# A change to a kernel

A Trainium2 kernel in raw Bass. Each change is traced through the code before it is run; then its result is given, and at the end why.

## The inputs

From the reference program:

~~~python
D_MODEL = 1024
BATCH = 1
SEQ = 256
DEPTH = 1
N_BRANCH = 4
BRANCH_W = D_MODEL // 4
POOL_WINDOWS = (2, 4, 8, 16)
POOL_GROUPS = len(POOL_WINDOWS)
POOL_GW = BRANCH_W // POOL_GROUPS
SG_HEADS = 4
SG_CHUNK = 128
SG_HD = BRANCH_W // SG_HEADS
CONV_WIDTH = 31
ATT_HEADS = 4
ATT_HD = BRANCH_W // ATT_HEADS
ATT_BLOCK = 128
COL_SIZES = (
    BRANCH_W,
    2 * BRANCH_W,
    2 * BRANCH_W,
    BRANCH_W,
    BRANCH_W,
    BRANCH_W,
    ATT_HEADS,
    N_BRANCH * D_MODEL,
)
COL_TOTAL = int(sum(COL_SIZES))
COL_SPLITS = tuple(int(i) for i in np.cumsum(COL_SIZES)[:-1])
N_EXPERTS = 64
TOP_K = 6
N_GROUPS = 8
TOPK_GROUPS = 4
EXPERT_FF = 256
SHARED_FF = 256
ROUTE_SCALE = 2.5
MOE_CHUNK = 128
EPS = 1e-6
N_MOD = 6
kernel_name = "hybrid_pool_sgmlp_conformer_fox_moe_adaln"
_drawn_inputs = setup_inputs
def setup_inputs(seed: int = 0) -> dict:
    key = jax.random.key(seed)
    ks = jax.random.split(key, 32)
    f32 = jnp.float32
    n = lambda i, shape: jax.random.normal(ks[i], shape, dtype=f32)
    L, D, E = DEPTH, D_MODEL, N_EXPERTS
    return {
        "x": n(0, (BATCH, SEQ, D)),
        "c": n(1, (BATCH, D)),
        "w_in": n(2, (L, D, COL_TOTAL)) * D ** -0.5,
        "b_f": 3.0 + 0.5 * n(3, (L, ATT_HEADS)),
        "pool_w": n(4, (L, POOL_GROUPS, POOL_GW, POOL_GW)) * POOL_GW ** -0.5,
        "pool_scale": 1.0 + 0.1 * n(5, (L, BRANCH_W)),
        "sg_ln_g": 1.0 + 0.1 * n(6, (L, BRANCH_W)),
        "sg_ln_b": 0.02 * n(7, (L, BRANCH_W)),
        "sg_w": n(8, (L, SG_HEADS, SG_CHUNK, SG_CHUNK)) * (0.5 * SG_CHUNK ** -0.5),
        "sg_b": 1.0 + 0.1 * n(9, (L, SG_HEADS, SG_CHUNK)),
        "conv_w": n(10, (L, CONV_WIDTH, BRANCH_W)) * CONV_WIDTH ** -0.5,
        "conv_b": 0.02 * n(11, (L, BRANCH_W)),
        "conv_ln_g": 1.0 + 0.1 * n(12, (L, BRANCH_W)),
        "conv_ln_b": 0.02 * n(13, (L, BRANCH_W)),
        "w_branch": n(14, (L, N_BRANCH, BRANCH_W, D)) * BRANCH_W ** -0.5,
        "w_out": n(15, (L, D, D)) * D ** -0.5,
        "mix_norm_g": 1.0 + 0.1 * n(16, (L, D)),
        "ffn_norm_g": 1.0 + 0.1 * n(17, (L, D)),
        "ada_w": n(18, (L, D, N_MOD * D)) * (0.5 * D ** -0.5),
        "ada_b": 0.02 * n(19, (L, N_MOD * D)),
        "router_w": n(20, (L, D, E)) * D ** -0.5,
        "router_bias": 0.01 * n(21, (L, E)),
        "exp_w1": n(22, (L, E, D, EXPERT_FF)) * D ** -0.5,
        "exp_w3": n(23, (L, E, D, EXPERT_FF)) * D ** -0.5,
        "exp_w2": n(24, (L, E, EXPERT_FF, D)) * EXPERT_FF ** -0.5,
        "shared_w1": n(25, (L, D, SHARED_FF)) * D ** -0.5,
        "shared_w3": n(26, (L, D, SHARED_FF)) * D ** -0.5,
        "shared_w2": n(27, (L, SHARED_FF, D)) * SHARED_FF ** -0.5,
        "final_norm_g": 1.0 + 0.1 * n(28, (D,)),
    }
def setup_inputs(seed=0):
    import zlib
    import numpy as np
    out = dict(_drawn_inputs(seed))
    spreads = {}
    factors = {'sg_ln_g': 3.095, 'sg_ln_b': 26.535, 'conv_b': 3.527, 'conv_ln_b': 3.761}
    for name, (base, spread) in spreads.items():
        noise = np.random.default_rng([zlib.crc32(name.encode()), seed]).standard_normal(out[name].shape)
        drawn = base * np.exp(spread * noise) if base else spread * noise
        out[name] = __import__('jax').numpy.asarray(drawn.astype(out[name].dtype))
    for name, factor in factors.items():
        out[name] = (out[name] * factor).astype(out[name].dtype)
    return out
~~~

## The kernel

This version passes the check below. Parts that the changes do not touch are left out, as marked.

~~~python
from contextlib import ExitStack
import concourse.bass as bass
from concourse import mybir
F32 = mybir.dt.float32
I32 = mybir.dt.int32
F32R = mybir.dt.float32r
ALU = mybir.AluOpType
ACT = mybir.ActivationFunctionType
AX = mybir.AxisListType.X
P = 128
D = 1024
T = 256
TB = T // P
KD = D // P
# ... lines 15 to 19 left out
E = 64
# ... lines 21 to 26 left out
PAIRS = E // 2
MAX_PASS = P // CAP
# ... lines 29 to 34 left out
STEPS = PAIRS // RING_PAIRS
GROUP = 4
BODY_PAIRS = 2 * GROUP
BODIES = PAIRS // BODY_PAIRS
SPLIT = BODIES // 2
SPAN = GROUP * P
# ... lines 41 to 44 left out
AHEAD = 2
N_GATE = 16
# ... lines 47 to 49 left out
def unit_plan():
    units = [("ada", i) for i in range(8)] + [("mix", i) for i in range(8)]
    for g in range(N_GATE):
# ... lines 53 to 82 left out
def decoder_layer(nc, a, out):
    with ExitStack() as ctx:
# ... lines 85 to 109 left out
        h2_hT = sb("h2_hT", [P, 4 * D])
        hT = h2_hT[:, 2 * D:].rearrange("p (k t) -> p k t", k=KD)
        xg = h2_hT[:, :].rearrange("p (m k s) -> p m k s", m=GROUP, k=KD)
# ... lines 113 to 149 left out
        h2 = reg2[:, :].rearrange("p (b d) -> p b d", b=TB)
# ... lines 151 to 187 left out
        take = sb("take", [P, 2, GROUP, TB, 2 * CAP], F32R)
        give = sb("give", [P, 2, P], F32R)
# ... lines 190 to 192 left out
        h_part = [sb(f"h_part{i}", [P, TB, KD, P], F32R) for i in range(2)]
        y_part = [sb(f"y_part{i}", [P, D], F32R) for i in range(2)]
        hid_s = router[:, :, :].rearrange("p k e -> p (k e)").rearrange("p (t f) -> p t f", t=TB)
        sc_T = turned[:, 0, :, :]
        def gathered_at(parity, m, k):
            return xg[:, k // 2, k % 2 * GROUP + m, :] if parity else xg[:, m, k % 2 * GROUP + k // 2, :]
        def gathered_row(parity, k):
            return xg[:, k // 2, k % 2 * GROUP:(k % 2 + 1) * GROUP, :] if parity else xg[:, :, k % 2 * GROUP + k // 2, :]
# ... lines 201 to 212 left out
        bank = [ctx.enter_context(nc.psum_tensor(f"bank{i}", [P, 512], F32)) for i in range(8)]
        B_UNIT = [0, 1]
        B_CAST = [3, 3, 3, 3, 3, 3, 3, 2]
        B_OUT = [0, 1, 2, 3]
        B_GATH, B_HID, B_Y = 4, 5, [6, 7]
        B_FIRST = [6, 3]
        B_SCORE = [0, 1]
        B_SHARED = [7, 4]
        landed = [sem(f"landed{s}") for s in range(SLOTS)]
        w13_landed = [sem(f"w13_landed{r}") for r in range(RING_PAIRS)]
        w2_landed = [sem(f"w2_landed{r}") for r in range(RING_PAIRS)]
        w13_used = [sem(f"w13_used{r}") for r in range(RING_PAIRS)]
        w2_used = [sem(f"w2_used{r}") for r in range(RING_PAIRS)]
        names = """x_in const_in par_in misc_in late_in bias_in v_step a_step p_step
            final_in c_sig c_rep x_sq x_var x_rstd xn_done xT_done ada_done ada_read col_done acc_step ac_done h_done
            unit_done f_done f_read exp_f cum_done cum_rows  conv_done
            q_done k_done tv_done sigv_done v_var v_rstd vn_done tu_done sigu_done
            sgw_done sg_done sg_y pooled_done pool_mm pool_y zero_done
            csum_done conv_c cvar_done conv_var conv_rstd conv_n conv_sig conv_y
            logits_done logit_done exp_done prob_done pT_done pT_read av_done av_y
# ... lines 233 to 239 stand in the diff
        def cn(name, lo=0, hi=None):
            at = C_AT[name]
            return const[:, at + lo:at + (CONST[name] if hi is None else hi)]
        def pr(name, lo=0, hi=None):
            at = P_AT[name]
            return par[:, at + lo:at + (PARAM[name] if hi is None else hi)]
        ident = cn("ident")
        def unit(u):
            return ring[:, SLOT[u], :]
        def linker(eng, s):
            count = [0]
# ... lines 251 to 277 left out
        def _(sp):
# ... lines 279 to 295 left out
            def load_step(use, it):
                for r in range(RING_PAIRS):
                    sp.wait_ge(w13_used[r], use)
# ... lines 299 to 301 left out
                    sp.wait_ge(w2_used[r], use)
# ... lines 303 to 312 left out
            with sp.Fori(1, STEPS - 1) as it:
                load_step(it, it)
            sp.wait_ge(S["npass_done"], 1)
            passes = sp.value_load(n_pass[0:1, 0:1], min_val=1, max_val=MAX_PASS)
            with sp.Fori(STEPS - 1, passes * STEPS) as use:
                load_step(use, use % STEPS)
            for k in range(4):
                sp.wait_ge(S["fin_done"], k + 1)
                tb, hf = k // 2, k % 2
                sp.dma_start(out[0, tb * P:(tb + 1) * P, hf * 512:(hf + 1) * 512],
                             h2[:, tb, hf * 512:(hf + 1) * 512]).then_inc(S["stored"], 16)
            sp.wait_ge(S["stored"], 64)
        @block.gpsimd
        def _(pool):
# ... lines 327 to 340 left out
            pool.wait_ge(S["xT_done"], 2 * KD)
            fill(qa[HD:KA, :, :], 1.0, 5)
            fill(ka[HD:KA, :, :], 1.0, 6)
            pool.wait_ge(S["sg_y"], 1)
            pool.wait_ge(S["pool_mm"], 1)
            pool.dma_start(shared_w2, a["shared_w2"][0].rearrange("(p j) d -> p (j d)", j=2)).then_inc(S["sw2_in"], 16)
            pool.wait_ge(S["pT_done"], HEADS)
            pool.wait_ge(S["av_done"], 1)
            for dst, v in ((gate_m, 2), (scale_b, 4), (shift_f, 3), (gate_f, 5)):
                pool.dma_start(dst, a["ada_bp"][0:1, v * D:(v + 1) * D].partition_broadcast(P)).then_inc(S["bias_in"], 16)
            pool.dma_start(scale_f, a["ffn_norm_g"][0:1, :].partition_broadcast(P)).then_inc(S["bias_in"], 16)
# ... lines 352 to 360 stand in the diff
            act.dma_start(par[:, :], a["par"]).then_inc(S["par_in"], 16)
            act.dma_start(const[:, 0:C_EARLY], a["const"][:, 0:C_EARLY]).then_inc(S["const_in"], 16)
            act.wait_ge(S["par_in"], 16)
            act.activation(csig[:, :], pr("c"), ACT.Sigmoid).then_inc(S["c_sig"], 1)
            act.wait_ge(S["x_in"], 16)
            for tb in range(TB):
                link(act.activation(junk[:, :], x_sb[:, tb, :], ACT.Square, accum_out=ssq[:, tb:tb + 1]))
            act.activation(ssq[:, 2:4], ssq[:, 0:2], ACT.Copy, scale=1.0 / D).then_inc(S["x_sq"], 1)
            act.wait_ge(S["x_var"], 1)
            act.activation(rstd[:, 2:4], rstd[:, 0:2], ACT.Sqrt).then_inc(S["x_rstd"], 1)
            for i in range(4):
                act.wait_ge(S["ada_done"], 2 * i + 2)
                act.activation(part[:, i, :], bank[i][:, :], ACT.Copy).then_inc(S["ada_read"], 1)
# ... lines 374 to 388 left out
            for h in range(HEADS):
                lo = 64 * (h % 2)
                ins = act.activation(qa[0:HD, h, :], ub(2)[lo:lo + HD, (h // 2) * T:(h // 2 + 1) * T], ACT.Copy,
# ... lines 392 to 397 left out
            for h in range(HEADS):
                lo = 64 * (h % 2)
                ins = act.activation(ka[0:HD, h, :], ub(3)[lo:lo + HD, (h // 2) * T:(h // 2 + 1) * T], ACT.Copy)
# ... lines 401 to 405 left out
            act.activation(v_sb[:, :, :].rearrange("p b c -> p (b c)"), ub(4)[:, :], ACT.Copy)\
# ... lines 407 to 414 left out
            def probs_turned(h):
                act.wait_ge(S["pT_done"], h + 1)
                act.activation(probT[:, h, :], bank[4 + h][:, 0:384], ACT.Copy).then_inc(S["pT_read"], 1)
# ... lines 418 to 420 left out
            act.activation(zv[:, :, :].rearrange("p b c -> p (b c)"), ub(5)[:, :], ACT.Copy)\
# ... lines 422 to 425 left out
            act.activation(zu[:, :, :].rearrange("p b c -> p (b c)"), ub(6)[:, :], ACT.Copy)\
# ... lines 427 to 430 left out
            act.activation(zp[:, :, PP:PP + T], ub(7)[:, :].rearrange("p (j t) -> p j t", j=2), ACT.Copy)\
# ... lines 432 to 441 left out
            act.activation(y[:, 3, :, :].rearrange("p j t -> p (j t)"), bank[4][:, :], ACT.Copy).then_inc(S["av_y"], 1)
            for g in range(N_GATE):
# ... lines 444 to 460 left out
            def h2_turned(tb):
                for q in range(2):
                    act.wait_ge(S["h2T_done"], 2 * tb + q + 1)
                    act.activation(hT[:, 4 * q:4 * q + 4, tb * P:(tb + 1) * P],
                                   bank[OUT_BANK[2 * tb + q]][:, :].rearrange("p (k t) -> p k t", k=4), ACT.Copy)\
                       .then_inc(S["h2T_read"], 1)
            def leading(tb):
                act.activation(h_part[0][:, tb, :, :], h2[:, tb, :].rearrange("p (q k) -> p k q", k=KD), ACT.Copy)\
                   .then_inc(S["part_done"], 1)
            def score_halves(tb):
                act.wait_ge(S["sc_half"], tb + 1)
                act.activation(sc_T[:, tb, 0:P], bank[B_SCORE[tb]][:, 0:P], ACT.Copy).then_inc(S["sc_read"], 1)
            def scores(tb):
                act.wait_ge(S["sc_mm"], tb + 1)
                act.activation(score[:, tb, :], bank[B_SCORE[tb]][:, P:P + E], ACT.Sigmoid).then_inc(S["score_done"], 1)
            square_2(0)
            square_2(1)
            root_2(0)
            square_2(2)
# ... lines 480 to 487 stand in the diff
            scores(1)
            leading(1)
            def shared_sigmoid(tb):
                act.wait_ge(S["sh_done"], tb + 1)
# ... lines 492 to 500 stand in the diff
                    n = use * BODY_PAIRS + m
                    r, step = m % 2, use * (BODY_PAIRS // 2) + m // 2
                    def copy_gathered(q):
                        act.wait_ge(S["gathered"], 2 * n + (KD + 1 + q))
                        act.activation(gathered_row(1 - m // GROUP, 2 * (m % GROUP) + q),
                                       bank[B_GATH][:, :].rearrange("p (m s) -> p m s", m=GROUP), ACT.Copy)\
                           .then_inc(S["gath_read"], 1)
                    act.wait_ge(w13_used[r], step + 1)
                    act.activation(sg1[:, :], bank[B_HID][:, 0:FF], ACT.Sigmoid).then_inc(S["sig1_done"], 1)
                    act.wait_ge(S["slot_gated"], 4 * n + 4)
                    act.activation(give[:, r, :], bank[B_Y[0]][:, 0:P], ACT.Copy)\
                       .then_inc(S["give_read"], 1)
                    copy_gathered(0)
                    act.wait_ge(S["turn_done"], n + 1)
                    act.activation(turned[:, r, :, :].rearrange("p k s -> p (k s)"), bank[B_HID][:, 0:2 * P], ACT.Copy)\
                       .then_inc(S["turn_read"], 1)
                    copy_gathered(1)
                    act.wait_ge(S["y0_done"], n + 1)
                    act.activation(y_part[0][:, 0:512], bank[B_Y[0]][:, :], ACT.Copy).then_inc(S["y_top"], 1)
                    act.wait_ge(w2_used[r], step + 1)
                    act.activation(y_part[0][:, 512:D], bank[B_Y[1]][:, :], ACT.Copy).then_inc(S["y_top"], 1)
            with act.Fori(0, SPLIT) as use:
                body(use)
            act.wait_ge(S["sh_T"], 1)
            act.activation(hidT_s[:, :, :, :].rearrange("p b j t -> p (b j t)"), bank[B_GATH][:, :], ACT.Copy)\
               .then_inc(S["sh_TT"], 1)
            act.wait_ge(S["npass_done"], 1)
            passes = act.value_load(n_pass[0:1, 0:1], min_val=1, max_val=MAX_PASS)
            with act.Fori(SPLIT, passes * BODIES) as use:
                body(use)
            for tb in range(TB):
                for k in (2 * tb, 2 * tb + 1):
                    cols = slice((k % 2) * 512, (k % 2 + 1) * 512)
                    act.wait_ge(S["x3_done"], k + 1)
                    act.activation(h2[:, tb, cols], x_sb[:, tb, cols], ACT.Square, accum_out=ssq[:, k:k + 1])\
# ... lines 536 to 539 left out
        def _(dve):
# ... lines 541 to 582 left out
            link(dve.scalar_tensor_tensor(out=fz[:, 2, :], in0=fz[:, 0, :], scalar=0.0, in1=fz[:, 1, :],
                                          op0=ALU.min, op1=ALU.subtract))
# ... lines 585 to 589 left out
            def conv_taps(first, last):
                for i in range(first, last):
# ... lines 592 to 601 left out
            def accumulate(i):
                m, half = i // 2, i % 2
                u = ("ada", N_EARLY + i)
                w = unit(u).rearrange("p (k n) -> p k n", k=4)
                acc = part2[:, m % 2, :]
                dve.wait_ge(landed[SLOT[u]], 16 * (FILLS[u] + 1))
                if half == 0 and m >= 2:
                    dve.wait_ge(S["cast_done"], m - 1)
                for q in range(4):
                    at = cact[:, 4 * half + q:4 * half + q + 1]
                    if half or q:
                        dve.wait_ge(S["acc_step"], 4 * i + q)
                        ins = dve.scalar_tensor_tensor(out=acc, in0=w[:, q, :], scalar=at, in1=acc, op0=ALU.mult, op1=ALU.add)
                    else:
                        ins = dve.tensor_scalar(acc, w[:, q, :], at, None, ALU.mult)
                    ins.then_inc(S["acc_step"], 1)
                dve.wait_ge(S["acc_step"], 4 * i + 4)
                dve.sem_inc(S["acc_done"], 1)
# ... lines 620 to 673 left out
            dve.tensor_tensor(pooled[:, :, :], pooled[:, :, :], zp[:, :, PP:], ALU.subtract).then_inc(S["pooled_done"], 1)
            dve.wait_ge(S["v_rstd"], 1)
            for tb in range(TB):
                link(dve.tensor_scalar(zv[:, tb, :], zv[:, tb, :], mv[:, tb, 0:1], rstd[:, 14 + tb:15 + tb],
                                       ALU.subtract, ALU.mult))
# ... lines 679 to 690 left out
            def conv_norm_1():
                dve.wait_ge(S["csum_done"], 1)
                link(dve.tensor_scalar(mean_c[:, :], bank[7][:, 0:T], 1.0 / BW, None, ALU.mult))
                for j in range(2):
                    link(dve.tensor_tensor(conv[:, j, :], conv[:, j, :], mean_c[:, :], ALU.subtract))
# ... lines 696 to 712 left out
            def cast_out(m):
# ... lines 714 to 723 left out
                ins.then_inc(S["cast_read"], 1)
            conv_norm_1()
            accumulate(0)
            conv_norm_2()
            accumulate(1)
            dve.wait_ge(S["conv_rstd"], 1)
            for j in range(2):
                link(dve.tensor_tensor(conv[:, j, :], conv[:, j, :], mean_c[:, :], ALU.mult))
                dve.tensor_scalar(conv[:, j, :], conv[:, j, :], pr("conv_g", j, j + 1), pr("conv_beta", j, j + 1),
                                  ALU.mult, ALU.add).then_inc(S["conv_n"], 1)
            dve.wait_ge(S["conv_sig"], 1)
            dve.tensor_tensor(y[:, 2, :, :], conv[:, :, :], sq_c[:, :, :], ALU.mult).then_inc(S["conv_y"], 1)
            for g in range(N_GATE):
# ... lines 737 to 744 stand in the diff
                dve.wait_ge(S["out_mm"], k + 1)
                if k == 0:
                    dve.wait_ge(S["cast_read"], 6)
                if k:
                    dve.wait_ge(S["x2_done"], k)
                link(dve.tensor_tensor(gb[:, :], bank[OUT_BANK[k]][:, :], gate_m[:, cols], ALU.mult))
                dve.tensor_tensor(x_sb[:, tb, cols], x_sb[:, tb, cols], gb[:, :], ALU.add).then_inc(S["x2_done"], 1)
                dve.wait_ge(S["x2_done"], k + 1)
                link(dve.tensor_tensor(h2[:, tb, cols], x_sb[:, tb, cols], scale_f[:, cols], ALU.mult))
            def norm_2(tb):
                dve.wait_ge(S["x2_sq"], 2 * tb + 2)
                link(dve.tensor_scalar(rstd[:, 4 + tb:5 + tb], ssq[:, 4 + 2 * tb:5 + 2 * tb], ssq[:, 5 + 2 * tb:6 + 2 * tb], EPS,
                                       ALU.add, ALU.add))
                dve.reciprocal(rstd[:, 4 + tb:5 + tb], rstd[:, 4 + tb:5 + tb]).then_inc(S["x2_var"], 1)
                dve.wait_ge(S["x2_rstd"], tb + 1)
                dve.scalar_tensor_tensor(out=h2[:, tb, :], in0=h2[:, tb, :], scalar=rstd[:, 6 + tb:7 + tb],
                                         in1=shift_f[:, :], op0=ALU.mult, op1=ALU.add).then_inc(S["h2_done"], 1)
            def trailing(tb):
                dve.wait_ge(S["part_done"], tb + 1)
                dve.tensor_tensor(h_part[1][:, tb, :, :], h2[:, tb, :].rearrange("p (q k) -> p k q", k=KD),
                                  h_part[0][:, tb, :, :], ALU.subtract).then_inc(S["rest_done"], 1)
            residual_2(0)
            residual_2(1)
            norm_2(0)
            residual_2(2)
            trailing(0)
            residual_2(3)
            norm_2(1)
            def pick(tb, vals, n, k, m_gt, m_eq, m_pre):
                link(dve.max(top8[:, tb, :], vals))
                kth = top8[:, tb, k - 1:k].to_broadcast([P, n])
                link(dve.tensor_tensor(m_gt, vals, kth, ALU.is_gt))
                link(dve.tensor_tensor(m_eq, vals, kth, ALU.is_equal))
                link(dve.tensor_reduce(need[:, tb:tb + 1], m_gt, AX, ALU.add))
                link(dve.tensor_scalar(need[:, tb:tb + 1], need[:, tb:tb + 1], -1.0, float(k), ALU.mult, ALU.add))
                link(dve.tensor_tensor_scan(m_pre, cn("ones", 0, n), m_eq, 0.0, ALU.mult, ALU.add))
                link(dve.scalar_tensor_tensor(out=m_eq, in0=m_pre, scalar=need[:, tb:tb + 1], in1=m_eq,
                                              op0=ALU.is_le, op1=ALU.mult))
                return dve.tensor_tensor(m_gt, m_gt, m_eq, ALU.add)
            def route(tb):
# ... lines 785 to 798 left out
            def place(tb):
# ... lines 800 to 804 left out
                for m in range(GROUP):
                    pp = pos[:, tb, 2 * m:2 * m + 2].unsqueeze(2).to_broadcast([P, 2, CAP])
                    dve.tensor_tensor(take[:, 0, m, tb, :].rearrange("p (e s) -> p e s", e=2), iota, pp, ALU.is_equal)\
                       .then_inc(S["take_built"], 1)
# ... lines 809 to 814 left out
            def build(m, first, before):
                sl = slice(first, first + 2) if isinstance(first, int) else bass.ds(first, 2)
                if not isinstance(first, int):
                    dve.wait_ge(S["pos_next"], before)
                pp = pos[:, :, sl].unsqueeze(3).to_broadcast([P, TB, 2, CAP])
                dve.tensor_tensor(take[:, m // GROUP, m % GROUP, :, :].rearrange("p t (e s) -> p t e s", e=2), iota_2, pp,
                                  ALU.is_equal).then_inc(S["take_built"], 2)
                dve.wait_ge(S["take_built"], before * 2 + 2)
                dve.tensor_scalar(pos[:, :, sl], pos[:, :, sl], -float(CAP), None, ALU.add).then_inc(S["pos_next"], 1)
            def pair_gates(r, first):
                sl = slice(first, first + 2) if isinstance(first, int) else bass.ds(first, 2)
                dve.tensor_copy(turner[:, r, P:P + 8].rearrange("p (t i e) -> p t i e", t=TB, i=2), gate_parts[:, :, :, sl])\
                   .then_inc(S["pair_gates"], 1)
            def shared_product(tb):
                dve.wait_ge(S["sh_sig"], tb + 1)
                link(dve.tensor_tensor(hid_s[:, tb, :], hid_s[:, tb, :], bank[B_SHARED[tb]][:, 0:FF], ALU.mult))
                dve.tensor_tensor(hid_s[:, tb, :], hid_s[:, tb, :], bank[B_SHARED[tb]][:, FF:2 * FF], ALU.mult)\
                   .then_inc(S["sh_hid"], 1)
            dve.wait_ge(S["late_in"], 32)
            route(0)
            route(1)
            place(0)
# ... lines 837 to 849 stand in the diff
            link(dve.tensor_scalar(wsum[:, :], wsum[:, :], ROUTE_SCALE, None, ALU.mult))
            link(dve.tensor_tensor(gates[:, :, 0:E], gt[:, :, :], wsum[:, :].unsqueeze(2).to_broadcast([P, TB, E]), ALU.mult))
            link(dve.tensor_copy(gate_parts[:, :, 0, :], gates[:, :, :]))
            link(dve.tensor_tensor(gate_parts[:, :, 1, :], gates[:, :, :], gate_parts[:, :, 0, :], ALU.subtract))
# ... lines 854 to 859 stand in the diff
                    n = use * BODY_PAIRS + m
                    r = m % 2
                    dve.wait_ge(S["sig1_done"], n + 1)
                    dve.tensor_tensor(th[:, :], sg1[:, :], bank[B_HID][:, 0:FF], ALU.mult).then_inc(S["th_done"], 1)
                    dve.wait_ge(S["gate_mm"], n + 1)
                    for tb in range(TB):
                        for e in range(2):
                            q, at = slice(CAP * (2 * tb + e), CAP * (2 * tb + e + 1)), P + 4 * tb + e
                            dve.tensor_reduce(slot_gate[q, r:r + 1], bank[B_Y[0]][q, at:at + 3:2], AX, ALU.add)\
                               .then_inc(S["slot_gated"], 1)
                    dve.wait_ge(S["th_done"], n + 1)
                    dve.wait_ge(S["slot_gated"], 4 * n + 4)
                    dve.scalar_tensor_tensor(out=hid[:, :], in0=th[:, :], scalar=slot_gate[:, r:r + 1],
                                             in1=bank[B_HID][:, FF:2 * FF], op0=ALU.mult, op1=ALU.mult)\
                       .then_inc(S["hid_done"], 1)
                    dve.wait_ge(S["turn_done"], n + 1)
                    first = (use + 1) % BODIES * (2 * BODY_PAIRS) + 2 * m
                    build(m, first, n + BODY_PAIRS)
                    pair_gates(r, use % BODIES * (2 * BODY_PAIRS) + 2 * (m + 2) if m < BODY_PAIRS - 2 else first - 2 * (BODY_PAIRS - 2))
                    for hf in range(2):
                        cols = slice(hf * 512, (hf + 1) * 512)
                        dve.wait_ge(S["y_top"], 2 * n + (hf + 1))
                        dve.tensor_tensor(y_part[1][:, cols], bank[B_Y[hf]][:, :], y_part[0][:, cols], ALU.subtract)\
                           .then_inc(S["y_split"], 1)
            with dve.Fori(0, SPLIT) as use:
                body(use)
            dve.wait_ge(S["npass_done"], 1)
            passes = dve.value_load(n_pass[0:1, 0:1], min_val=1, max_val=MAX_PASS)
            with dve.Fori(SPLIT, passes * BODIES) as use:
                body(use)
            dve.wait_ge(S["final_in"], 16)
            for tb in range(TB):
                for k in (2 * tb, 2 * tb + 1):
                    cols = slice((k % 2) * 512, (k % 2 + 1) * 512)
                    dve.wait_ge(S["sum_done"], k % 2 + 1)
                    if k == 0:
                        dve.wait_ge(S["cast_read"], 8)
                    if k:
                        dve.wait_ge(S["x3_done"], k)
                    link(dve.tensor_tensor(gb2, bank[B_OUT[k]][:, :], gate_f[:, cols], ALU.mult))
# ... lines 900 to 905 left out
                for hf in range(2):
                    cols = slice(hf * 512, (hf + 1) * 512)
                    dve.scalar_tensor_tensor(out=h2[:, tb, cols], in0=x_sb[:, tb, cols], scalar=rstd[:, 10 + tb:11 + tb],
                                             in1=final_g[:, cols], op0=ALU.mult, op1=ALU.mult).then_inc(S["fin_done"], 1)
        @block.tensor
        def _(pe):
            def mm(o, lhsT, rhs, start=True, stop=True):
                return pe.matmul(o, lhsT, rhs, start=start, stop=stop, skip_group_check=True)
# ... lines 914 to 916 left out
            def ada(i):
# ... lines 918 to 920 left out
                for q in range(4):
                    ins = mm(bank[i // 2][32 * q:32 * q + 32, :], crep[:, 4 * (i % 2) + q, :], w[:, q, :], i % 2 == 0, i % 2 == 1)
# ... lines 923 to 950 left out
            def channels(i, u):
                b, w = begin_unit(i, u)
                for m in range(2):
                    for k in range(KD):
                        ins = mm(b[:, m * T:(m + 1) * T], w[:, k, m * P:(m + 1) * P], hT[:, k, :], k == 0, k == KD - 1)
                ins.then_inc(S["unit_done"], 1)
            def tokens(i, u):
                b, w = begin_unit(i, u)
                for tb in range(TB):
                    for k in range(KD):
                        ins = mm(b[:, tb * BW:(tb + 1) * BW], hT[:, k, tb * P:(tb + 1) * P], w[:, k, :], k == 0, k == KD - 1)
                ins.then_inc(S["unit_done"], 1)
            def logits(h):
                b = bank[4 + h]
                mm(b[:, 0:P], qa[:, h, 0:P], ka[:, h, 0:P])
                mm(b[:, P:P + T], qa[:, h, P:T], ka[:, h, :]).then_inc(S["logits_done"], 1)
# ... lines 967 to 976 left out
            for k in range(KD):
                ins = mm(bank[7][0:HEADS, 0:T], wf[:, k, :], hT[:, k, :], k == 0, k == KD - 1)
# ... lines 979 to 993 left out
            def attend():
                pe.wait_ge(unit_read[0], 3)
                for h in range(HEADS):
# ... lines 997 to 999 left out
                    mm(bank[4][lo:lo + HD, c:c + P], v_sb[:, 0, vh], probT[:, h, 0:P])
                    mm(bank[4][lo:lo + HD, c + P:c + T], v_sb[:, 0, vh], probT[:, h, P:T], True, False)
                    ins = mm(bank[4][lo:lo + HD, c + P:c + T], v_sb[:, 1, vh], probT[:, h, T:T + P], False, True)
                ins.then_inc(S["av_done"], 1)
            def spatial():
                pe.wait_ge(S["vn_done"], TB)
                pe.wait_ge(S["sgw_done"], HEADS)
                for h in range(HEADS):
                    lo, c = 64 * (h % 2), (h // 2) * T
                    for tb in range(TB):
                        ins = mm(bank[5][lo:lo + HD, c + tb * P:c + (tb + 1) * P], zv[:, tb, h * HD:(h + 1) * HD],
                                 sgw[:, h, :])
                ins.then_inc(S["sg_done"], 1)
            def pool_linear():
                pe.wait_ge(S["pooled_done"], 1)
                for j in range(2):
                    ins = mm(bank[6][:, j * T:(j + 1) * T], pool_w[:, j, :], pooled[:, j, :])
                ins.then_inc(S["pool_mm"], 1)
            def channel_sum(b, src, done):
                for j in range(2):
                    ins = mm(b[:, 0:T], cn("ones", 0, P), src[:, j, :], j == 0, j == 1)
                ins.then_inc(done, 1)
            def cast(m):
                pe.wait_ge(S["acc_done"], 2 * m + 2)
                if m:
                    pe.wait_ge(S["cast_read"], min(m, 6))
                mm(bank[B_CAST[m]][:, :], cn("ones", 0, P), part2[:, m % 2, :]).then_inc(S["cast_done"], 1)
            def branch(g):
# ... lines 1028 to 1038 left out
                for m in range(2):
                    for j in range(2):
                        ins = mm(b[:, m * T:(m + 1) * T], w[:, n, j, m * P:(m + 1) * P], y[:, n, j, :], j == 0, j == 1)
                ins.then_inc(S["branch_done"], 1)
            for g in range(N_GATE):
# ... lines 1044 to 1047 left out
                    spatial()
                    pool_linear()
                if g == CONV_AT - 1:
                    pe.wait_ge(S["conv_done"], 2 * TAPS)
                    channel_sum(bank[7], conv, S["csum_done"])
                if g == CONV_AT:
                    pe.wait_ge(S["conv_c"], 1)
                    pe.wait_ge(S["pool_y"], 2)
                    channel_sum(bank[6], sq_c, S["cvar_done"])
                if g % 2 and g >= 5:
                    cast((g - 5) // 2)
                if g >= LAG:
# ... lines 1060 to 1067 stand in the diff
                    for k in range(4):
                        ins = pe.transpose(bank[OUT_BANK[2 * tb + q]][:, k * P:(k + 1) * P],
                                           h2[:, tb, 4 * q + k::KD], ident)
                    ins.then_inc(S["h2T_done"], 1)
            for i in range(4):
                ready(("out", i))
            for k in range(4):
                tb, hf = k // 2, k % 2
                if k == 0:
                    pe.wait_ge(S["conv_var"], 1)
                    pe.wait_ge(S["conv_c"], 1)
                if k == 2:
                    pe.wait_ge(S["gb_done"], N_GATE)
                if k == 3:
                    turn_h2(0)
                for j in range(KD):
                    pe.wait_ge(S["merged_done"], 3 * (j // 2 + 1))
                    w = unit(("out", j // 2))
                    ins = mm(bank[OUT_BANK[k]][:, :], merged[:, j, tb * P:(tb + 1) * P],
                             w[:, (j % 2) * D + hf * 512:(j % 2) * D + (hf + 1) * 512], j == 0, j == KD - 1)
                ins.then_inc(S["out_mm"], 1)
            cast(7)
            def route_half(tb):
                pe.wait_ge(S["h2T_read"], 2 * tb + 2)
                if tb == 0:
                    pe.wait_ge(S["late_in"], 32)
                for k in range(0, KD, 2):
                    for c in range(2):
                        ins = mm(bank[B_SCORE[tb]][E * c:E * c + E, 0:P], router[:, k + c, :], hT[:, k + c, tb * P:(tb + 1) * P],
                                 k == 0, k == KD - 2)
                ins.then_inc(S["sc_half"], 1)
            def route_sum(tb):
                pe.wait_ge(S["sc_read"], tb + 1)
                mm(bank[B_SCORE[tb]][:, P:P + E], sc_T[:, tb, 0:P], cn("fold")).then_inc(S["sc_mm"], 1)
# ... lines 1102 to 1105 left out
            def shared_hidden(tb, first, last):
                for k in range(first, last):
                    ins = mm(bank[B_SHARED[tb]][:, :].rearrange("p (w f) -> p w f", w=2), hT[:, k, tb * P:(tb + 1) * P],
                             sw13[:, :, k, :], k == 0, k == KD - 1)
                if last == KD:
                    ins.then_inc(S["sh_done"], 1)
            def rank(tb):
                pe.wait_ge(S["picked_done"], tb + 1)
                mm(bank[B_SCORE[tb]][:, 256:256 + E], cn("strict"), picked[:, tb, :])
                mm(bank[B_SCORE[tb]][:, 256 + E:256 + 2 * E], cn("ones", 0, P), picked[:, tb, :]).then_inc(S["rank_done"], 1)
            def gather(group, k, to=B_GATH):
                for tb in range(TB):
                    rows = bank[to][:, :].rearrange("p (m t s) -> p m t s", m=GROUP, t=TB)[:, :, tb, :]
                    for i in range(2):
# ... lines 1120 to 1163 stand in the diff
                        for q in range(4):
                            side = slice(CAP * q, CAP * (q + 1))
# ... lines 1166 to 1187 stand in the diff
                            for q in range(4):
                                side = slice(CAP * q, CAP * (q + 1))
# ... lines 1190 to 1198 stand in the diff
            ins.then_inc(S["sh_T"], 1)
            pe.wait_ge(S["sw2_in"], 16)
            pe.wait_ge(S["sh_TT"], 1)
            for k in range(4):
                tb, hf = k // 2, k % 2
                for j in range(2):
                    mm(bank[B_OUT[k]][:, :], hidT_s[:, tb, j, :],
                       shared_w2[:, j * D + hf * 512:j * D + (hf + 1) * 512], False, False)
            passes = pe.value_load(n_pass[0:1, 0:1], min_val=1, max_val=MAX_PASS)
# ... lines 1208 to 1217 stand in the diff
    i, j = np.arange(P)[:, None], np.arange(P)[None, :]
    c["ident"][:] = i == j
    c["upper"][:] = i <= j
    c["strict"][:] = i < j
    c["ones"][:] = 1
    causal = np.where(j <= i, 0, NEG).astype(np.float32)
    c["mask"][:, 0:P] = causal
    c["mask"][:, 2 * P:3 * P] = causal
    t = np.arange(T) + 1
    for g in range(4):
        c["inv"][64 * (g % 2):64 * (g % 2) + 64, (g // 2) * T:(g // 2 + 1) * T] = 1.0 / np.minimum(t, 2 ** (g + 1))
    c["iota"][:] = np.arange(CAP)
# ... lines 1230 to 1271 left out
~~~

## The check

Each version is built for the chip and then run in the instruction-level simulator with its race detector on. The run must end, and the outputs must be finite and agree with the reference within bounds. A version can fail by a data race, a semaphore race, a deadlock, NaN or inf, wrong values, a read of memory that it has not written, or a refusal by the build. The simulator fills memory that was never written with NaN and refuses most reads of bytes that still belong to an earlier tile.

## Change 1, to the kernel above

~~~diff
--- before.py
+++ after.py
@@ -233,7 +233,7 @@
             gb_done merged_done branch_done acc_done cast_done cast_read out_mm
             x2_done x2_sq x2_var x2_rstd h2_done h2T_done h2T_read
             part_done rest_done sc_half sc_read sc_mm score_done picked_done rank_done npass_done sh_done sh_sig sh_hid sh_T sh_TT sw2_in
-            take_built pair_gates gate_mm slot_gated gathered gath_read sig1_done th_done hid_done turn_done turn_read
+            take_built pair_gates gate_mm slot_gated gathered gath_read first_read sig1_done th_done hid_done turn_done turn_read
             give_read y0_done y_top y_split pos_next sum_done x3_done x3_sq x3_var x3_rstd fin_done stored""".split()
         S = {n: sem(n) for n in names}
         unit_read = [sem(f"unit_read{b}") for b in range(2)]
@@ -352,9 +352,6 @@
             pool.wait_ge(S["h2_done"], TB)
             pool.dma_start(final_g, a["final_norm_g"].rearrange("(o d) -> o d", o=1).partition_broadcast(P))\
                 .then_inc(S["final_in"], 16)
-            pool.memset(give[:, 1, :].bitcast(F32), 0.0).then_inc(S["give_read"], 1)
-            for i in range(2):
-                pool.memset(y_part[i][:, :].bitcast(F32), 0.0).then_inc(S["y_split"], 1)
         @block.scalar
         def _(act):
             link = linker(act, S["a_step"])
@@ -480,8 +477,8 @@
             h2_turned(0)
             leading(0)
             square_2(3)
+            score_halves(0)
             root_2(1)
-            score_halves(0)
             scores(0)
             h2_turned(1)
             score_halves(1)
@@ -492,9 +489,9 @@
                 act.activation(hid_s[:, tb, :], bank[B_SHARED[tb]][:, 0:FF], ACT.Sigmoid).then_inc(S["sh_sig"], 1)
             shared_sigmoid(0)
             shared_sigmoid(1)
-            for k in range(KD):
+            for k in range(0, KD, 2):
                 act.wait_ge(S["gathered"], k + 1)
-                act.activation(gathered_row(0, k), bank[B_FIRST[k % 2]][:, :].rearrange("p (m s) -> p m s", m=GROUP), ACT.Copy)\
+                act.activation(gathered_row(0, k), bank[B_FIRST[0]][:, :].rearrange("p (m s) -> p m s", m=GROUP), ACT.Copy)\
                    .then_inc(S["gath_read"], 1)
             def body(use):
                 for m in range(BODY_PAIRS):
@@ -737,8 +734,9 @@
                 merge(g)
                 if g % 2 and g >= 3:
                     cast_out((g - 3) // 2)
-                if g + AHEAD < N_GATE - 1:
+                if g + AHEAD < N_GATE - 2:
                     accumulate(g + AHEAD)
+            accumulate(N_GATE - 2)
             accumulate(N_GATE - 1)
             def residual_2(k):
                 tb, cols = k // 2, slice((k % 2) * 512, (k % 2 + 1) * 512)
@@ -837,13 +835,16 @@
             place(1)
             trailing(1)
             passes_needed()
+            for k in range(1, KD, 2):
+                dve.wait_ge(S["gathered"], k + 1)
+                dve.tensor_copy(gathered_row(0, k), bank[B_FIRST[1]][:, :].rearrange("p (m s) -> p m s", m=GROUP))\
+                   .then_inc(S["first_read"], 1)
             shared_product(0)
             dve.wait_ge(S["take_built"], 2 * GROUP)
             dve.tensor_scalar(pos[:, :, 0:2 * GROUP], pos[:, :, 0:2 * GROUP], -float(CAP), None, ALU.add)\
                .then_inc(S["pos_next"], GROUP)
             for m in range(GROUP, BODY_PAIRS):
                 build(m, 2 * m, m)
-            shared_product(1)
             link(dve.tensor_tensor(gt[:, :, :], score[:, :, :], picked[:, :, :], ALU.mult))
             link(dve.tensor_reduce(wsum[:, :], gt[:, :, :], AX, ALU.add))
             link(dve.reciprocal(wsum[:, :], wsum[:, :]))
@@ -854,6 +855,7 @@
             for r in range(2):
                 link(dve.tensor_copy(turner[:, r, 0:P], ident))
                 pair_gates(r, 2 * r)
+            shared_product(1)
             cast_out(7)
             def body(use):
                 for m in range(BODY_PAIRS):
@@ -1060,8 +1062,7 @@
                     branch(g - LAG)
             for g in range(N_GATE - LAG, N_GATE):
                 branch(g)
-                if g == N_GATE - 2:
-                    cast(6)
+            cast(6)
             def turn_h2(tb):
                 pe.wait_ge(S["h2_done"], tb + 1)
                 for q in range(2):
@@ -1120,44 +1121,43 @@
                         ins = mm(rows, h_part[i][:, tb, k, :], take[:, group, :, tb, :], i == 0, i == 1)
                 ins.then_inc(S["gathered"], 1)
             route_half(0)
+            shared_hidden(0, 0, 1)
             route_sum(0)
-            shared_hidden(0, 0, 3)
+            shared_hidden(0, 1, 2)
             turn_h2(1)
+            shared_hidden(0, 2, 3)
+            route_half(1)
             shared_hidden(0, 3, 4)
-            route_half(1)
             route_sum(1)
             shared_hidden(0, 4, KD)
+            shared_hidden(1, 0, 1)
             rank(0)
-            shared_hidden(1, 0, 1)
+            shared_hidden(1, 1, 3)
             rank(1)
-            shared_hidden(1, 1, KD)
+            shared_hidden(1, 3, KD)
             pe.wait_ge(S["take_built"], 2 * GROUP)
             pe.wait_ge(S["rest_done"], TB)
             for k in range(KD):
                 if k >= 2:
-                    pe.wait_ge(S["gath_read"], k - 1)
+                    pe.wait_ge(S["first_read" if k % 2 else "gath_read"], k // 2)
                 gather(0, k, B_FIRST[k % 2])
+            pe.wait_ge(S["first_read"], KD // 2)
             pe.wait_ge(S["npass_done"], 1)
-            pe.wait_ge(S["give_read"], 1)
-            pe.wait_ge(S["cast_read"], 8)
-            pe.wait_ge(S["y_split"], 2)
-            pe.wait_ge(S["gath_read"], KD)
-            for k in range(4):
-                mm(bank[B_OUT[k]][:, :], give[:, 1, :], y_part[0][:, 0:512], True, False)
-            pe.wait_ge(S["sh_hid"], TB)
-            def scatter(b, hf, stop=False):
+            def scatter(b, hf, start=False, stop=False):
                 for i in range(2):
                     for tb in range(TB):
                         side = slice(2 * CAP * tb, 2 * CAP * (tb + 1))
                         ins = mm(bank[B_OUT[2 * tb + hf]][:, :], give[side, b, :], y_part[i][side, hf * 512:(hf + 1) * 512],
-                                 False, stop and i == 1)
+                                 start and i == 0, stop and i == 1)
                 return ins
             def body(use):
                 for m in range(BODY_PAIRS):
                     n = use * BODY_PAIRS + m
+                    first = isinstance(use, int) and n == 0
+                    opening = isinstance(use, int) and n == 1
                     r, gm, parity = m % 2, m % GROUP, m // GROUP
                     step = use * (BODY_PAIRS // 2) + m // 2
-                    pe.wait_ge(S["gath_read"], 2 * n + KD)
+                    pe.wait_ge(S["gath_read"], 2 * n + KD // 2)
                     pe.wait_ge(w13_landed[r], (step + 1) * 64)
                     w13 = ring[:, 6 * r:6 * r + 4, :].rearrange("p (e w) (k f) -> p e w k f", e=2, k=KD)
                     for k in range(KD):
@@ -1166,22 +1166,28 @@
                             ins = mm(bank[B_HID][side, :].rearrange("p (w f) -> p w f", w=2),
                                      gathered_at(parity, gm, k)[:, side], w13[:, q % 2, :, k, :], k == 0, k == KD - 1)
                     ins.then_inc(w13_used[r], 1)
-                    pe.wait_ge(S["y_split"], 2 * n + 2)
+                    if not first:
+                        pe.wait_ge(S["y_split"], 2 * n)
                     pe.wait_ge(S["pair_gates"], n + 1)
                     mm(bank[B_Y[0]][:, 0:P + 8], take[:, parity, gm, :, :], turner[:, r, :]).then_inc(S["gate_mm"], 1)
                     if gm == 0:
                         pe.wait_ge(S["take_built"], 2 * n + 4 * GROUP)
+                    if first:
+                        pe.wait_ge(S["sh_hid"], TB)
                     gather(1 - parity, 2 * gm)
-                    scatter(1 - r, 0)
+                    if opening:
+                        pe.wait_ge(S["cast_read"], 8)
+                    if not first:
+                        scatter(1 - r, 0, opening)
+                        scatter(1 - r, 1, opening)
                     pe.wait_ge(S["hid_done"], n + 1)
                     for j in range(2):
                         ins = pe.transpose(bank[B_HID][:, j * P:(j + 1) * P], hid[:, j::2], ident)
                     ins.then_inc(S["turn_done"], 1)
-                    pe.wait_ge(S["gath_read"], 2 * n + (KD + 1))
+                    pe.wait_ge(S["gath_read"], 2 * n + (KD // 2 + 1))
                     gather(1 - parity, 2 * gm + 1)
-                    scatter(1 - r, 1)
                     pe.wait_ge(S["turn_read"], n + 1)
-                    pe.wait_ge(S["give_read"], n + 2)
+                    pe.wait_ge(S["give_read"], n + 1)
                     pe.wait_ge(w2_landed[r], (step + 1) * 32)
                     for hf in range(2):
                         for j in range(2):
@@ -1190,9 +1196,10 @@
                                 ins = mm(bank[B_Y[hf]][side, :], turned[:, r, j, side],
                                          ring[:, 6 * r + 4 + q % 2, j * D + hf * 512:j * D + (hf + 1) * 512], j == 0, j == 1)
                         ins.then_inc(w2_used[r] if hf else S["y0_done"], 1)
-            with pe.Fori(0, SPLIT) as use:
+            body(0)
+            with pe.Fori(1, SPLIT) as use:
                 body(use)
-            pe.wait_ge(S["gath_read"], 2 * BODY_PAIRS * SPLIT + KD)
+            pe.wait_ge(S["gath_read"], 2 * BODY_PAIRS * SPLIT + KD // 2)
             for tb in range(TB):
                 for j in range(2):
                     ins = pe.transpose(bank[B_GATH][:, (2 * tb + j) * P:(2 * tb + j + 1) * P], hid_s[:, tb, j::2], ident)
@@ -1208,10 +1215,10 @@
             with pe.Fori(SPLIT, passes * BODIES) as use:
                 body(use)
             last = passes * (2 * PAIRS)
-            pe.wait_ge(S["y_split"], last + 2)
-            pe.wait_ge(S["give_read"], passes * PAIRS + 1)
+            pe.wait_ge(S["y_split"], last)
+            pe.wait_ge(S["give_read"], passes * PAIRS)
             for hf in range(2):
-                scatter(1, hf, True).then_inc(S["sum_done"], 1)
+                scatter(1, hf, stop=True).then_inc(S["sum_done"], 1)
 def constants():
     import numpy as np
     c = {n: np.zeros((P, w), np.float32) for n, w in CONST.items()}
~~~

### Trace

1. The hunks, in order.
 - Names: semaphore `first_read` is added.
 - Pool: the memsets of `give[:, 1, :]` and both `y_part` go, with one `give_read` and two `y_split` increments.
 - Act: `score_halves(0)` moves before `root_2(1)`; the first gathers are copied only for even k, from `B_FIRST[0]` = bank 6.
 - DVE: the last `accumulate` calls are regrouped; odd-k copies from bank 3 are added with `first_read`; `shared_product(1)` moves after `pair_gates`.
 - PE: `cast(6)` moves after the last branch; the `shared_hidden` slices change; the first gathers wait on two semaphores; the zeroing matmuls go; `scatter` gains `start`; body 0 is peeled; both scatters precede the `hid_done` wait; offsets change; the tail waits change.

2. Accumulate order. Before, g = 0..12 issued accumulate 2..14, then 15 followed. Now g = 0..11 issues 2..13, then 14 and 15. `accumulate(14)` has m=7, half 0, and waits `cast_done` >= 6, so casts 0..5. Those come at odd g = 5..15, that is 5,7,9,11,13,15, in the PE loop. `cast(5)` needs `acc_done` >= 12, met by accumulate 11 at g=9. `cast(6)` needs 14 = accumulate 13 at g=11, and `cast_read` >= 6. DVE reads cast m at g = 2m+3, so `cast_out(5)` is at g=13 and `cast_out(6)` at g=15. `cast_out(6)` waits for `cast(6)`, now issued after every branch.

3. Does that close a cycle? `merge(15)` precedes `cast_out(6)` on DVE and needs the last branch at most. PE issues branches up to 15 before `cast(6)`; those may wait for merges of earlier g only. Before, `cast(6)` followed branch 14; now it follows branch 15. If branch 15 waited for merge 13 or 14, those come before `cast_out(6)`. No DVE item before merge 15 needs `cast(6)`. `cast(6)` itself needs `acc_done` 14, issued at g=11. Its bank is `B_CAST[6]` = 3, read by `cast_out(5)` under `cast_read` >= 6. The ring loads feeding ("ada", ...) slots follow a left-out plan, but accumulate 14 moves only behind merge 13..15 and `cast_out(6)`. Could ("out", i) weights share a slot freed by accumulate 14? They are needed after `cast(6)`, which does not need accumulate 14, so that is acyclic.

4. `cast(7)` stays after out_mm k=3, whose `turn_h2(0)` needs `h2_done`, after residuals; accumulate 14 and 15 precede these on DVE. It writes `B_CAST[7]` = bank 2, waiting `cast_read` >= 6. `OUT_BANK` is not printed, and the unchanged ordering applies. Bank 3 is written by `cast(6)` and read by `cast_out(6)`; `residual_2(0)` waits `cast_read` >= 6 while program order already has 7. For out_mm, the unchanged `conv_var` waits stand; OUT banks against bank 3 after `cast(6)` depend on `OUT_BANK`. Out_mm k=2 or 3 needs `gb_done` >= 16 before k=2. If one of these used bank 3, `cast_out(6)` would need its own guard. `cast(6)` still precedes out_mm on PE as before, so this hazard is unchanged in form. However the timing of `cast_out(6)` relative to out_mm is: out_mm waits `merged_done` 12, whose increments could precede `cast_out(6)` in both versions.

5. Act reorder: `score_halves(0)` waits `sc_half` >= 1, from `route_half(0)`, which needs `h2T_read` 2 (`h2_turned(0)`, earlier on Act) and `late_in`. PE reaches `route_half(0)` after `cast(7)`, which needs `acc_done` 16 and the out matmuls. Out_mm k=3 comes before it, and `square_2(3)` precedes on Act. DVE `norm_2(1)` waits `x2_rstd` from `root_2(1)`, but `route_half(0)` needs no `norm_2(1)`. `late_in` is a DMA whose issuer is not printed; the DVE itself waits on it later. `turn_h2(1)` needs `h2_done` 2, so `root_2(1)`, so `score_halves(0)`, whose `sc_half` is earlier on PE. `root_2(1)` now waits for `route_half(0)`, no loop.

6. PE order: `route_half(0)`, hidden k 0, `route_sum(0)`, hidden 1, `turn_h2(1)`, hidden 2, `route_half(1)`. `route_half(1)` waits `h2T_read` 4. Hidden for tb 0 reads `hT[:, k, 0:128]`, ready at `h2T_read` 2. Coverage: 0; 1; 2; 3; 4..7, complete. For tb 1: 0; 1..2; 3..7, after `route_half(1)`, complete. Start occurs only at k == 0. Bank 7 is `B_SHARED[0]`, bank 4 `B_SHARED[1]`. Does `turn_h2(1)` write `OUT_BANK[2..3]` = bank 7? Hidden 0..3 straddled it before too, so that bank stays distinct.

7. Act's `scores(0)` then `h2_turned(1)`: `route_sum(0)` precedes `turn_h2(1)` on PE, closed.

8. First gathers. k=0 to bank 6, k=1 to bank 3; k=2 waits `gath_read` 1, k=3 `first_read` 1, up to k=6 `gath_read` 3 and k=7 `first_read` 3. Act's even copies wait `gathered` 1,3,5,7; DVE's odd copies wait 2,4,6,8. `gathered` is incremented only on PE, so thresholds are monotone. Even row k=2 goes to bank 6, read by Act copy 1. Good. Bank 3 before k=1: who last used it? Formerly the same k=1 gather went there, after `cast_out(6)`; `take_built` 8 comes after DVE's `cast_out(6)`, and residuals. Closed.

9. DVE cycle test: the odd copies sit after `passes_needed()` and before `shared_product(0)` and the build loop. PE gathers need `take_built` 8 (place 0 and 1) and `rest_done` 2 (`trailing(1)`), all earlier on DVE. Even copies on Act follow `shared_sigmoid(1)`, which needs `sh_done` 2, before the gathers on PE. `passes_needed` is left out; it raises `npass_done` and may need PE's `rank`, which precedes. No cycle.

10. Destination of the copies: `gathered_row(0, k)` for odd k, and for even k? The index is `k % 2 * GROUP + k // 2`: even k covers 0..3, odd k covers 4..7. `xg` m index 0..3 has 1024 columns each, spanning all 4096 columns of `h2_hT`. `hT` is the upper half, columns 2048..4095. Is `hT` still being read by PE? `shared_hidden` is earlier on PE than the gathers, and matmuls complete in order, so `gathered` covers it. Does the lower half hold `h2`? `h2` is in `reg2`; its storage beyond that is unprinted. If `reg2` were the lower half, `trailing(1)` on DVE and `leading(1)` on Act precede through `rest_done`. F32R dtype: whether `h2_hT` is F32 with F32R matmul operands concerns both engines alike; a VectorE `tensor_copy` from PSUM to SBUF is legal with one input.

11. Does the odd half reach PE? `pe.wait_ge(S["first_read"], KD // 2)` closes it at 4. The even half: body 0, m=0 waits `gath_read` 2n+4 = 4. Body copies: Act adds 2 per n, so after n=0, 6; n=1 waits 6. Mid gather waits 2n+5: first of the pair read. At n=0 that is 5. `gather(1 - parity, 2*gm)` at n=0 writes bank 4. `copy_gathered(q)` waits `gathered` 2n+9+q: 8 first gathers then 9 and 10. Consistent. After SPLIT bodies the wait is 16*SPLIT+4, consistent.

12. Bank 4 at n=0 holds shared hidden tb 1, read by `shared_product(1)`. `if first: pe.wait_ge(S["sh_hid"], TB)` stands before that gather. `sh_hid` 2 comes after DVE's builds, gates, turner and `pair_gates`. Does DVE's path there need PE? `build(4..7)` waits `pos_next` m; place's `take_built` 8; then builds add 2 each, `take_built` 8..16. `build(m)` waits `take_built` 2m+2: m=4 gives 10. PE's earlier waits include `pair_gates` 1, before `sh_hid`. `take[:, 1]` is first written there. DVE's path does need PE's `gathered` and, through `sh_sig`, `sh_done`, but both come earlier on PE, so acyclic. `take_built` wait at n=0: 2*0+16 = 16, m 4..7 done. Good.

13. Bank 7 and bank 6 at n=0: `mm(bank[B_Y[0]][:, 0:P+8])` writes bank 6, after Act's `gath_read` 4. Bank 7 is written by hf=1 y matmul, after `hid_done` 1, hence after `shared_product(0)`. Bank 5 `B_HID` was used earlier by unprinted work; unchanged. Race between `shared_product` on `hid_s` and the rest: `hid_s` aliases `router`, read by `route_half`, before; fine.

14. `turner` r: `pair_gates(0,0)` and `(1,4)`? The call is `pair_gates(r, 2 * r)`, unchanged; it counts 2. PE n=0 waits 1, n=1 waits 2.

15. Does the scatter start correctly? n=0: none. n=1: r=1, scatters `give[.., 0]` with y of pair 0, start True at i=0 for both tb. `scatter(1-r, 0, opening)`: for i=0, tb 0: bank 0 start; tb 1: bank 2 start; i=1 start False. hf=1: banks 1 and 3. Each bank gets exactly one start, over full 128 partitions and 512 columns. Its contraction uses `side` of 64 rows if 2*CAP = 64. Output covers all 128 partitions, so bits are set everywhere. Good.

16. Banks 0..3 before n=1: bank 0/1 are read by scores and rank on DVE and Act. `cast_read` 8 is awaited at n=1, and DVE's `cast_out(7)` follows every DVE use. Act's `scores(1)` precedes. Bank 3 by `first_read` 4. Before `cast_read` 8 can complete, all that DVE needs of PE, `cast(7)` included, is issued before `body(0)`. At n=0 PE waits `hid_done` 1, which follows `cast_out(7)` on DVE anyway.

17. `y_split` counts: DVE adds 2 per n. At n the wait is 2n, all previous splits done: n=1 waits 2. This lets `bank[B_Y[0]]` be overwritten. Previously the two memsets raised it by 2. At n both scatters read `y_part` of n-1. y_part[0] is overwritten by Act at n after `y0_done` n+1, incremented after both scatters on PE. y_part[1] follows `y_top`. Good.

18. `give_read`: Act adds one per n after `slot_gated`; PE at n waits n+1 before the y matmul into bank 6. Scatter at n=1 uses `give[:, 0]`, written at n=0, awaited as `give_read` 1. `give[:, r]` written at n on Act, read by the scatter at n+1; next overwritten at n+2 by Act after `slot_gated` 4(n+2)+4, which follows `gate_mm` n+3, issued after scatter n+1 on PE. Closed.

19. Does moving hf=1 scatter earlier matter? It reads `y_part[.., 512:]` after `y_split` 2n, both halves. Fine. Shared matmuls after SPLIT add with start False onto banks 0..3, already opened. `body(0)` uses `isinstance(use, int)`, true; in the Fori, m=0 at use=1 is n=8, so `first`/`opening` are False. With use=0, `step` is an int; `gather` and indices are static. SPLIT: BODIES = 32/8 = 4, SPLIT 2, so `Fori(1, 2)` runs one trip, as Act and DVE run `Fori(0, 2)`.

20. Tail: `y_split` last = passes*64; 32 pairs × 2 per pass. `give_read` passes*32. Final scatter uses r=1, the last pair is odd. `sum_done` reaches 2. Nothing else waits on the removed increments: Act's and DVE's bodies do not wait on `give_read` or `y_split`. Rows of `y_part` never cleared: y matmuls write side q of CAP rows for q 0..3, full 128, so no unwritten row is read.

21. Weighing: every count shift balances. The riskiest new access is the n=0 gather into bank 4 under `shared_product(1)`, closed by `pe.wait_ge(S["sh_hid"], TB)`; next is the DVE copy, closed by the `first_read` wait of 4. Residual risk lies in unprinted `cast_out` and branch code and the extra semaphore. The forecast is a pass.

Verdict before the run: it passes the check (chance of passing: 80 in 100).

### Result

The version passed the check.

## Why change 1 passed

A near version failed with a data race:

~~~text
RaceCondition: Single-core race (core 0)
WRITE(h2_hT) without proper synchronization with prior op READ(h2_hT) which is DVE instruction #352, but this WRITE is only synchronized with DVE instructions through #351.
Prior Instruction I-1753 : DVE TensorTensor wait:S[part_done]>=2 out=[dt.float32r@h_part1_set+1280:[[2048, 128], [1, 256]]] in=[dt.float32@h2_hT_set+1026:[[4096, 128], [1, 2], [8, 128]], dt.float32r@h_part0_set+1280:[[2048, 128], [1, 256]]] op=AluOpType.subtract  update:S[rest_done]++1
[cut]
~~~

From that version to this one (the hunks that bear on the fault; 4 others are left out):

~~~diff
--- before.py
+++ after.py
@@ -489,9 +489,9 @@
                 act.activation(hid_s[:, tb, :], bank[B_SHARED[tb]][:, 0:FF], ACT.Sigmoid).then_inc(S["sh_sig"], 1)
             shared_sigmoid(0)
-            for k in range(KD):
+            shared_sigmoid(1)
+            for k in range(0, KD, 2):
                 act.wait_ge(S["gathered"], k + 1)
-                act.activation(gathered_row(0, k), bank[B_FIRST[k % 2]][:, :].rearrange("p (m s) -> p m s", m=GROUP), ACT.Copy)\
+                act.activation(gathered_row(0, k), bank[B_FIRST[0]][:, :].rearrange("p (m s) -> p m s", m=GROUP), ACT.Copy)\
                    .then_inc(S["gath_read"], 1)
-            shared_sigmoid(1)
             def body(use):
                 for m in range(BODY_PAIRS):
@@ -758,13 +758,13 @@
                 dve.scalar_tensor_tensor(out=h2[:, tb, :], in0=h2[:, tb, :], scalar=rstd[:, 6 + tb:7 + tb],
                                          in1=shift_f[:, :], op0=ALU.mult, op1=ALU.add).then_inc(S["h2_done"], 1)
-            def trailing(tb, first, last):
+            def trailing(tb):
                 dve.wait_ge(S["part_done"], tb + 1)
-                dve.tensor_tensor(h_part[1][:, tb, first:last, :], h2[:, tb, :].rearrange("p (q k) -> p k q", k=KD)[:, first:last, :],
-                                  h_part[0][:, tb, first:last, :], ALU.subtract).then_inc(S["rest_done"], 1)
+                dve.tensor_tensor(h_part[1][:, tb, :, :], h2[:, tb, :].rearrange("p (q k) -> p k q", k=KD),
+                                  h_part[0][:, tb, :, :], ALU.subtract).then_inc(S["rest_done"], 1)
             residual_2(0)
             residual_2(1)
             norm_2(0)
             residual_2(2)
-            trailing(0, 0, KD)
+            trailing(0)
             residual_2(3)
             norm_2(1)
@@ -834,7 +834,10 @@
             place(0)
             place(1)
-            for k in range(0, KD, 2):
-                trailing(1, k, k + 2)
+            trailing(1)
             passes_needed()
+            for k in range(1, KD, 2):
+                dve.wait_ge(S["gathered"], k + 1)
+                dve.tensor_copy(gathered_row(0, k), bank[B_FIRST[1]][:, :].rearrange("p (m s) -> p m s", m=GROUP))\
+                   .then_inc(S["first_read"], 1)
             shared_product(0)
             dve.wait_ge(S["take_built"], 2 * GROUP)
@@ -1132,15 +1135,12 @@
             shared_hidden(1, 1, 3)
             rank(1)
-            shared_hidden(1, 3, 6)
+            shared_hidden(1, 3, KD)
             pe.wait_ge(S["take_built"], 2 * GROUP)
+            pe.wait_ge(S["rest_done"], TB)
             for k in range(KD):
-                if k % 2 == 0:
-                    pe.wait_ge(S["rest_done"], 2 + k // 2)
                 if k >= 2:
-                    pe.wait_ge(S["gath_read"], k - 1)
+                    pe.wait_ge(S["first_read" if k % 2 else "gath_read"], k // 2)
                 gather(0, k, B_FIRST[k % 2])
-                if k == 1:
-                    shared_hidden(1, 6, 7)
-            shared_hidden(1, 7, KD)
+            pe.wait_ge(S["first_read"], KD // 2)
             pe.wait_ge(S["npass_done"], 1)
             def scatter(b, hf, start=False, stop=False):
~~~

The place most easily broken is the storage under `xg`. The message shows that `h2` for tb 1 is read from `h2_hT_set`, so the first gathered copies overwrite bytes that `trailing(1)` reads.

The near version cut `trailing(1)` into four pieces and let gather k=0 start at `rest_done` >= 2: `trailing(0)` plus one piece. The piece named in the message, offset 1026, covers k=2 and 3, the second. The writer is not named. It is likely the Act copy `gathered_row(0, 0)`, whose m=1 block spans columns 1024 to 1151 and overlaps that read. "through #351" fits a wait that covered only the first piece.

Here `trailing(1)` is one instruction, and `pe.wait_ge(S["rest_done"], TB)` stands before every first gather. Act's even copies wait on `gathered`, so they inherit that order. DVE's odd copies wait on `gathered` too. The upper half, `hT`, is safe because `shared_hidden(1, 3, KD)` precedes the gathers, and the Trainium skill's TensorE page says matmuls complete in program order. Both halves then reach PE through `first_read` >= 4 and `gath_read` >= 4.

The deciding rule comes from code and message: a write by Act or DVE needs a wait or an explicit drain covering every earlier read of its bytes.

On a chip. No chip run of this version is shown, and a pass in the simulator leaves that open.

The trace in hindsight. The forecast was right. Step 10 decided it: "If `reg2` were the lower half" then `rest_done` orders the readers. The message confirms `h2` lies in `h2_hT`, which the printed lines left open.

Step 3 is false in "accumulate 14 moves only behind merge 13..15 and `cast_out(6)`": it also moves behind `cast_out(5)`, which DVE issues at g=13. That adds no cycle, since accumulate 14 already waits for `cast(5)` through `cast_done` >= 6.

Step 12 is false in "`build(4..7)` waits `pos_next` m": there `first` is an int, and `if not isinstance(first, int)` skips that wait. Step 14 offers "`(1,4)`?", but `pair_gates(r, 2 * r)` at r=1 gives (1, 2).

Step 21 ranks bank 4 riskiest and leaves out `h2_hT`. Steps 3, 4, 6 and 9 rested on left-out branch, `OUT_BANK` and `passes_needed` lines; for this simulator run the pass settles them.

To carry over. When gathered copies overwrite a buffer whose old contents are still being split or multiplied, check that the wait before the first gather counts every earlier reader of those bytes, not merely the piece that this gather needs.
